# A change to a kernel

A Trainium2 kernel in Tile. Each change is traced through the code before it is run; then its result is given, and at the end why.

## The inputs

From the reference program:

~~~python
D_MODEL = 1024
BATCH = 1
SEQ = 1024
DEPTH = 1
D_MIX = D_MODEL
RET_WIDTH = D_MIX // 2
RET_HEADS = 4
RET_HEAD_DIM = RET_WIDTH // RET_HEADS
RET_CHUNK = 128
ROPE_BASE = 10000.0
SSM_WIDTH = D_MIX - RET_WIDTH
SSM_GROUP = 16
SSM_GROUPS = SSM_WIDTH // SSM_GROUP
SSM_STATE = 64
DT_MIN = 1e-3
DT_MAX = 1e-1
D_FF = 4 * D_MODEL
NORM_EPS = 1e-6
IN_COLS = 4 * RET_WIDTH + SSM_WIDTH
_first_inputs = first_inputs
CTX_LEN = 256
GRID_W = 64
D_SSM = D_MODEL
SSM_HEADDIM = 64
SSM_HEADS = D_SSM // SSM_HEADDIM
SSM_GROUPS_2 = 2
D_STATE = 128
D_CONV = 5
CHUNK = 128
D_POOL = D_MODEL
POOL_WINDOWS = (2, 4, 8, 16)
POOL_GROUP = D_POOL // len(POOL_WINDOWS)
D_MIX_2 = D_SSM + D_POOL
D_XBC = D_SSM + 2 * SSM_GROUPS_2 * D_STATE
D_IN_PROJ = D_SSM + D_XBC + 2 * SSM_HEADS + D_POOL
D_FF_2 = 4 * D_MODEL
EPS = 1e-6
IN_SPLITS = (D_SSM, D_SSM + D_XBC, D_SSM + D_XBC + 2 * SSM_HEADS)
_first_inputs_2 = second_inputs
_narrow_inputs = second_inputs
_drawn_inputs = setup_inputs
def setup_inputs(seed=0):
    out = dict(first_inputs(seed))
    for name, value in second_inputs(seed + 1).items():
        if name != "x":
            out[name + "_2"] = value
    return out
def setup_inputs(seed=0):
    import zlib
    import numpy as np
    out = dict(_drawn_inputs(seed))
    spreads = {}
    factors = {}
    for name, (base, spread) in spreads.items():
        noise = np.random.default_rng([zlib.crc32(name.encode()), seed]).standard_normal(out[name].shape)
        drawn = base * np.exp(spread * noise) if base else spread * noise
        out[name] = __import__('jax').numpy.asarray(drawn.astype(out[name].dtype))
    for name, factor in factors.items():
        out[name] = (out[name] * factor).astype(out[name].dtype)
    return out
~~~

## The kernel

This version passes the check below. Parts that the changes do not touch are left out, as marked.

~~~python
import math
from contextlib import ExitStack
import concourse.bass as bass
import concourse.tile as tile
from concourse import mybir
F32 = mybir.dt.float32
BF16 = mybir.dt.bfloat16
F32R = mybir.dt.float32r
I32 = mybir.dt.int32
AF = mybir.ActivationFunctionType
ALU = mybir.AluOpType
MULT, ADD, SUB = ALU.mult, ALU.add, ALU.subtract
P = 128
MAGIC = float(1.5 * 2**23)
EPS = 1e-6
NH = 4
E = mybir.EngineType
NP2 = 28
NP4 = 5
NR = 14
S5_LAG = 2
PACE = 125.0
WINDOWS = (2, 4, 8, 16)
def flat(ap):
    return ap.rearrange("p a b -> p (a b)")
class Pipe:
    def __init__(self, makers, period=1):
        self.makers, self.period, self.tick, self.active = list(makers), period, 0, []
    def step(self):
        if self.makers and self.tick % self.period == 0:
            self.active.append([self.makers.pop(0)(), None])
        self.tick += 1
        self.advance(self.active)
    def advance(self, some):
        for a in list(some):
            a[1] = next(a[0], self)
            if a[1] is self:
                self.active.remove(a)
    def drain(self, last=""):
        while self.makers or any(a[1] != last for a in self.active):
            if self.makers:
                self.active.append([self.makers.pop(0)(), None])
            self.advance([a for a in self.active if a[1] != last])
    def one(self):
        self.advance(self.active[:1])
    def busy(self):
        return bool(self.active or self.makers)
class Kern:
    def __init__(self, tc, ctx, A, out, dbg=None):
        self.tc, self.nc, self.A, self.out, self.dbg = tc, tc.nc, A, out, dbg or {}
# ... lines 51 to 53 left out
        self.cst = e(tc.tile_pool(name="cst", bufs=1))
        self.wp = e(tc.tile_pool(name="wp", bufs=1))
        self.ap = e(tc.tile_pool(name="act", bufs=1))
        self.bp = e(tc.tile_pool(name="big", bufs=1))
        self.dr = e(tc.tile_pool(name="dr", bufs=1, space=bass.MemoryType.DRAM))
        self.psp = e(tc.tile_pool(name="ps", bufs=1, space=bass.MemoryType.PSUM))
        nc = self.nc
        self.ident = self.const("ident", [P, P])
        self.mhalf = self.cst.tile([P, 16], F32, name="mhalf")
        nc.vector.memset(self.mhalf, -0.5)
        self.x1 = self.dr.tile([8, P, 1024], F32, name="x1d")
        self.x2 = self.dr.tile([8, P, 1024], F32, name="x2d")
        self.x3 = self.dr.tile([8, P, 1024], F32, name="x3d")
        self.hc_d = self.dr.tile([P, 8, 256], F32, name="hc_d")
        self.ada_d = self.dr.tile([8, 1024], F32, name="ada_d")
    def const(self, name, shape, pool=None):
        t = (pool or self.cst).tile(shape, F32, name="c_" + name)
        self.nc.sync.dma_start(t, self.A[name])
        return t
    def dump(self, name, ap):
        if name in self.dbg:
            self.nc.sync.dma_start(self.dbg[name], ap)
    def row(self, src, n, pool, tag=None, bufs=1):
        t = pool.tile([P, n], F32, tag=tag or "row", name="row", bufs=bufs)
        self.nc.sync.dma_start(t, src.to_broadcast([P, n]))
        return t
    def small(self, n=1):
        return self.cst.tile([P, 16], F32, tag="small", name="small", bufs=12)[:, 0:n]
    def big(self, name, shape=None):
        return self.bp.tile(shape or [P, 1024], F32, tag="p4", name=name, bufs=4)
    def ps(self, tag="mm"):
        bufs = {"mm": 3, "tr": 2, "aux": 3}[tag]
        return self.psp.tile([P, 512], F32, tag=tag, name="ps_" + tag, bufs=bufs)
    def wunit(self, src, eng=None):
        nc = self.nc
        w = src.shape[-1]
        raw = self.wp.tile([P, 1024], F32, tag="raw", name="raw", bufs=2)[:, 0:w]
        nc.sync.dma_start(raw, src)
        hi = self.wp.tile([P, 1024], F32R, tag="whi", name="whi", bufs=5)
        lo = self.wp.tile([P, 1024], F32R, tag="wlo", name="wlo", bufs=5)
        nc.scalar.copy(hi[:, 0:w], raw)
        (eng or nc.vector).tensor_tensor(lo[:, 0:w], raw, hi[:, 0:w].bitcast(F32), SUB)
        return hi, lo
    def actT(self):
        return (self.ap.tile([P, 8, 512], F32R, tag="ah", name="ah", bufs=2),
                self.ap.tile([P, 8, 512], F32R, tag="al", name="al", bufs=2))
    def mm3(self, ps, ah, al, bh, bl, first, last):
        mm = self.nc.tensor.matmul
        mm(ps, ah, bh, start=first, stop=False)
        mm(ps, ah, bl, start=False, stop=False)
        mm(ps, al, bh, start=False, stop=last)
    def split(self, hi, lo, src):
        self.nc.scalar.copy(hi, src)
        self.nc.vector.tensor_tensor(lo, src, hi.bitcast(F32), SUB)
    def rstd(self, ss, n, out=None):
        c = ss.shape[1]
        ms = self.small(c)
        self.nc.vector.tensor_scalar(ms, ss, 1.0 / n, EPS, MULT, ADD)
        r = self.small(c) if out is None else out
        self.nc.gpsimd.tensor_tensor(r, ms, self.mhalf[:, 0:c], ALU.pow)
        return r
    def sumsq(self, src, junk):
        ss = self.small(1)
        self.nc.scalar.activation(junk, src, AF.Square, accum_out=ss)
        return ss
    def transposes(self, src, dst_hi, dst_lo, tok, k0=0, nk=8):
        nc = self.nc
        for q in range(nk // 4):
            ps = self.ps("tr").rearrange("p (a b) -> p a b", b=P)
            for j in range(4):
                c = (4 * q + j) * P
                nc.tensor.transpose(ps[:, j], src[:, c:c + P], self.ident)
            ks = slice(k0 + 4 * q, k0 + 4 * q + 4)
            self.split(dst_hi[:, ks, tok], dst_lo[:, ks, tok], ps)
    def norm_T(self, src, pool, a_row, sh_row, xT, t):
        nc = self.nc
        h = pool.tile([P, 1024], F32, tag="p4", name="nh", bufs=3)
        r = self.rstd(self.sumsq(src, h), 1024)
        nc.vector.scalar_tensor_tensor(h, src, r, a_row, MULT, MULT)
        if sh_row is not None:
            (nc.vector if t % 2 else nc.gpsimd).tensor_tensor(h, h, sh_row, ADD)
        hi, lo = xT
        self.transposes(h, hi, lo, slice(t * P, t * P + P))
    def mark(self, first):
        bb = self.nc.cur_bb.bb.instructions
        want = {E.DVE, E.Activation} if first else {E.PE}
        todo = set(want)
        for i in reversed(bb):
            if i.engine in todo:
                self.anchor[i.engine] = i.name
                todo.discard(i.engine)
                if not todo:
                    break
    def side(self, step):
        n0 = len(self.nc.cur_bb.bb.instructions)
        step()
        for i in self.nc.cur_bb.bb.instructions[n0:]:
            a = self.anchor.get(i.engine)
            if a is not None:
                self.tc.add_manual_dep(i, a, mybir.DependencyInfo(mybir.DependencyClass.NoSync,
                                                                  mybir.DependencyReason.DATA), reason="side")
    def half(self, bg):
        if bg is not None:
            self.mark(False)
            self.side(bg)
    def stationary(self, unit, xT, ps, c0=0, nk=8, n=512, bg=None):
        wh, wl = unit
        xh, xl = xT
        for kt in range(nk):
            if kt == nk // 2:
                self.half(bg)
            c = slice(c0 + kt * P, c0 + kt * P + P)
            self.mm3(ps[:, 0:n], wh[:, c], wl[:, c], xh[:, kt, 0:n], xl[:, kt, 0:n], kt == 0, kt == nk - 1)
    def moving(self, src, xTs, evac, n=512, bg=None, units=None):
        units = units or [self.wunit(src[i]) for i in range(4)]
        for t in range(8):
            self.mark(True)
            xh, xl = xTs[t // 4]
            tok = slice((t % 4) * P, (t % 4) * P + P)
            ps = self.ps("mm")[:, 0:n]
            for kt in range(8):
                if kt == 4:
                    self.half(bg)
                wh, wl = units[kt // 2]
                c = slice((kt % 2) * n, (kt % 2) * n + n)
                self.mm3(ps, xh[:, kt, tok], xl[:, kt, tok], wh[:, c], wl[:, c], kt == 0, kt == 7)
            self.mark(False)
            evac(t, ps)
            yield
    def ffn(self, xTs, w1, w2, pool, finish, fin, side=None, last=""):
# ... lines 184 to 186 left out
        def tick():
            if fin.busy():
                fin.step()
        def ff1(units, h):
            out = []
            for u in units:
                self.mark(True)
                ps = self.ps("mm")
                self.stationary(u, xTs[h], ps, bg=tick)
                self.mark(False)
                r = pool.tile([P, 512], F32, tag="r", name="r", bufs=2)
                nc.scalar.activation(r, ps, AF.Relu)
                nc.gpsimd.tensor_tensor(r, r, r, MULT)
                hh = pool.tile([P, 512], F32R, tag="hh", name="hh", bufs=4)
                hl = pool.tile([P, 512], F32R, tag="hl", name="hl", bufs=4)
                self.split(hh, hl, r)
                out.append((hh, hl))
                self.side(tick)
            return out
        def ff2(b, h, hid, ws, ts=range(4)):
            for t in (4 * h + i for i in ts):
                if b == 0:
                    acc[t] = pool.tile([P, 1024], F32, tag=f"acc{t}", name=f"acc{t}", bufs=1)
                tok = slice((t % 4) * P, (t % 4) * P + P)
                self.mark(True)
                for n in range(2):
                    ns = slice(n * 512, n * 512 + 512)
                    ps = self.ps("aux" if n else "mm")
                    for i in range(2):
# ... lines 216 to 253 left out
    def pexp(self, pool, x, out, minus1=None, tag="p2", bufs=None):
        bufs = bufs or NP2
        v = self.nc.vector
        n = x.shape[1]
        def T(nm, dt=F32):
            return pool.tile([P, n], dt, tag=tag, name="pe_" + nm, bufs=bufs)
        xc, k, r, q = T("xc"), T("k"), T("r"), T("q")
        v.tensor_scalar(xc, x, 88.0, -87.0, ALU.min, ALU.max)
        v.tensor_scalar(k, xc, 1.0 / math.log(2.0), MAGIC, MULT, ADD)
        v.tensor_scalar(k, k, MAGIC, None, SUB)
        v.scalar_tensor_tensor(r, k, -0.693359375, xc, MULT, ADD)
        v.scalar_tensor_tensor(r, k, 2.12194440e-4, r, MULT, ADD)
# ... lines 266 to 277 left out
    def psincos(self, pool, b, sin, cos, cosm1, tag="p2"):
        v = self.nc.vector
        n, bufs = b.shape[1], NP2
        def T(nm):
            return pool.tile([P, n], F32, tag=tag, name="pe_" + nm, bufs=bufs)
        k, r, z, q = T("k"), T("r"), T("xc"), T("q")
        v.tensor_scalar(k, b, 1.0 / (2 * math.pi), MAGIC, MULT, ADD)
        v.tensor_scalar(k, k, MAGIC, None, SUB)
        c1 = 6.28125
        c2 = float(int((2 * math.pi - c1) * 2**22) / 2**22)
# ... lines 288 to 306 left out
    def cmul(self, eng, outr, outi, ar, ai, br, bi, t):
        eng.tensor_tensor(outr, ar, br, MULT)
        eng.tensor_tensor(t, ai, bi, MULT)
        eng.tensor_tensor(outr, outr, t, SUB)
        eng.tensor_tensor(outi, ar, bi, MULT)
        eng.tensor_tensor(t, ai, br, MULT)
        eng.tensor_tensor(outi, outi, t, ADD)
    def prenorm_u(self, p, xTs, U_d, params, nxt):
        nc, A = self.nc, self.A
        row = []
        T = lambda nm, dt=F32, n=512: p.tile([P, n], dt, tag="p2", bufs=NP2, name=nm)
        def load(t):
            if t < 4:
                b = self.big("x")
                nc.sync.dma_start(b, A["x"][t])
                x = [b[:, 0:512], b[:, 512:1024]]
            else:
                x = [T("x"), T("x")]
                for i in range(2):
                    nc.sync.dma_start(x[i], A["x"][t][:, 512 * i:512 * i + 512])
            if not row:
                for i in range(2):
                    row.append(T("grow"))
                    nc.sync.dma_start(row[i], A["norm_mix_pre"][:, 512 * i:512 * i + 512].to_broadcast([P, 512]))
            return x
        def norm(x, t):
            ss = self.small(2)
            for i in range(2):
                nc.scalar.activation(T("junk", BF16), x[i], AF.Square, accum_out=ss[:, i:i + 1])
            s = self.small(1)
            nc.vector.tensor_tensor(s, ss[:, 0:1], ss[:, 1:2], ADD)
            r = self.rstd(s, 1024)
            yield
            for i in range(2):
                nc.vector.scalar_tensor_tensor(x[i], x[i], r, row[i], MULT, MULT)
            yield
            for i in range(2):
                self.transposes(x[i], *xTs[t // 4], slice((t % 4) * P, (t % 4) * P + P), 4 * i, 4)
        xs = [load(t) for t in range(4)]
        units = [self.wunit(A["w_u"][ct], nc.gpsimd) for ct in range(4)]
        first = Pipe([lambda t=t: norm(xs[t], t) for t in range(4)])
        first.drain()
        xs += [load(t) for t in range(4, 8)]
        ud = U_d.rearrange("(s c) g n -> s c g n", c=16)
        rest = Pipe([lambda t=t: norm(xs[t], t) for t in range(4, 8)])
        step = lambda: rest.step() if rest.busy() else None
        uTs = [self.big("uT", [P, 8, P]) for ct in range(4)]
        for h in range(2):
            for ct in range(4):
                self.mark(True)
                ps = self.ps("mm")
                self.stationary(units[ct], xTs[h], ps, bg=step)
                self.mark(False)
                if h:
                    nxt.append(self.wunit(A["w_v"][ct]))
                nc.scalar.copy(uTs[ct][:, :, 64 * h:64 * h + 64].rearrange("p s n -> p n s"),
                               ps.rearrange("p (n s) -> p n s", s=8))
                if h:
                    for gl in range(8):
                        nc.sync.dma_start(ud[:, :, ct * 8 + gl].rearrange("s c n -> c s n"),
                                            uTs[ct][gl * 16:gl * 16 + 16])
                self.side(step)
                if h == 1 and ct == 0:
                    self.side(params)
    def s5_params(self, p):
        nc, v = self.nc, self.nc.vector
        A = self.A
        def T(nm, n=32):
            return p.tile([P, n], F32, tag="p2", bufs=NP2, name="s5" + nm)
# ... lines 376 to 390 left out
        sn, cs, cm1 = (T(nm, 256) for nm in ("sn", "cs", "cm1"))
        self.psincos(p, flat(ang), sn, cs, cm1)
        sn, cs, cm1 = (z.rearrange("p (m g) -> p m g", g=32) for z in (sn, cs, cm1))
        t, t2 = T("t", 256), T("t2", 256)
# ... lines 395 to 405 left out
        R = p.tile([P, 32], F32, name="s5R")
# ... lines 407 to 422 left out
        v.tensor_tensor(t[:, 0:32], nr, lim, MULT)
        v.tensor_tensor(qi, qi, t[:, 0:32], SUB)
        v.tensor_tensor(qi, qi, den, MULT)
        mr = p.tile([P, 8, 32], F32, name="s5mr")
        mi = p.tile([P, 8, 32], F32, name="s5mi")
# ... lines 428 to 435 left out
        lrs = p.tile([P, 9, 32], F32, name="s5lrs")
        lin = p.tile([P, 9, 32], F32, name="s5lin")
        v.tensor_scalar(flat(lrs), flat(pw), sgn, None, MULT)
        v.tensor_scalar(flat(lin), flat(pi), -1.0, None, MULT)
        sns = T("sns", 256).rearrange("p (m g) -> p m g", g=32)
        v.tensor_scalar(flat(sns), flat(sn), sgn, None, MULT)
        tabs = []
        for nm, n, first in (("j", 16, 1), ("i", 8, 5)):
            c = p.tile([P, 32, n], F32, name="s5c" + nm)
            s = p.tile([P, 32, n], F32, name="s5s" + nm)
# ... lines 446 to 448 left out
            m, lev = 1, first
            while m < n:
                sh = [P, 32, m]
                cm = cs[:, lev].unsqueeze(2).to_broadcast(sh)
                sm = sns[:, lev].unsqueeze(2).to_broadcast(sh)
                self.cmul(v, c[:, :, m:2 * m], s[:, :, m:2 * m], c[:, :, 0:m], s[:, :, 0:m], cm, sm, tt[:, :, 0:m])
                m, lev = 2 * m, lev + 1
            tabs.append((c, s))
        self.s5 = dict(R=R, mr=mr, mi=mi, lrs=lrs, lin=lin, tabs=tabs)
    def s5_part(self, p, e, U_d, Y_d):
        nc, v, g = self.nc, self.nc.vector, self.nc.gpsimd
        A, s5 = self.A, self.s5
        gs = slice(4 * e, 4 * e + 4)
        def T(nm):
            return p.tile([P, 4, P], F32, tag="p2", bufs=NP2, name="s5" + nm)
        def T4(nm):
            return T(nm).rearrange("p g (s c) -> p g s c", c=16)
        def quads(tag):
            return self.ps(tag).rearrange("p (a b) -> p a b", b=P)
        bc = p.tile([P, 4, 4, 16], F32, tag="s5bc", name="s5bc", bufs=2)
        nc.sync.dma_start(bc, A["s5_bc"][e])
        U = T("U")
        nc.sync.dma_start(U, U_d[:, gs, :])
        def combine(out, x, y, tr, ti, n):
            sh = [P, 4, n, 16]
            bx, by = (z.unsqueeze(2).to_broadcast(sh) for z in (x, y))
            br, bi = (z[:, 0:n, gs].rearrange("p s g -> p g s").unsqueeze(3).to_broadcast(sh) for z in (tr, ti))
            t = p.tile([P, 4, n, 16], F32, tag="s5ct", name="s5ct", bufs=1)
            g.tensor_tensor(t, by, bi, MULT)
            v.tensor_tensor(out, bx, br, MULT)
            v.tensor_tensor(out, out, t, ADD)
        BL = T4("BL")
        combine(BL, bc[:, 0], bc[:, 1], s5["mr"], s5["mi"], 8)
        CL = self.big("s5cl", [P, 4, 9, 16])
        combine(CL, bc[:, 2], bc[:, 3], s5["lrs"], s5["lin"], 9)
        Bb = T4("Bb")
        for i in range(4):
            g.tensor_scalar(Bb[:, i], BL[:, i, 7:8].to_broadcast([P, 8, 16]), 1.0, 0.0, MULT, ADD)
        yield
        ps = quads("tr")
        for i in range(4):
            nc.tensor.transpose(ps[:, i], BL[:, i].rearrange("p s c -> p (s c)"), self.ident)
        MB = T("MB")
        nc.scalar.copy(MB, ps)
        ps = quads("aux")
        for i in range(4):
            nc.tensor.matmul(ps[:, i], Bb[:, i].rearrange("p s c -> p (s c)"),
                             CL[:, i, 0:8].rearrange("p s c -> p (s c)"), start=True, stop=True)
        Rg = T("Rg")
        nc.scalar.copy(Rg, ps)
        To = T("To")
        g.memset(flat(To), 0.0)
        (cj, sj), (ci, si) = s5["tabs"]
        sh = [P, 4, 8, 16]
        bj = lambda z: z[:, gs].unsqueeze(2).to_broadcast(sh)
# ... lines 504 to 509 left out
        v.tensor_tensor(w4(s), bi(si), bj(cj), MULT)
        v.tensor_tensor(c, c, t, SUB)
        v.tensor_tensor(s, s, t2, ADD)
        yield
        for q in range(8):
            nc.sync.dma_start(To[q * 16:q * 16 + 16, :, q * 16:P], Rg[q * 16:q * 16 + 16, :, 0:P - q * 16])
        ps = quads("aux")
        for i in range(4):
            nc.tensor.matmul(ps[:, i], MB[:, i], U[:, i], start=True, stop=True)
        Sa, Sb = T("Sa"), T("Sb")
        nc.scalar.copy(Sa, ps)
        yield
        nc.sync.dma_start(Sb[0:64], Sa[64:128])
# ... lines 523 to 529 left out
        v.tensor_tensor(wa, wa, t, ADD)
        v.tensor_tensor(wb, wb, t2, SUB)
        za, zb = T("za"), T("zb")
        for z, w in ((za, wa), (zb, wb)):
            for i in range(4):
                v.tensor_tensor_scan(z[:, i], s5["R"][:, 4 * e + i:4 * e + i + 1].to_broadcast([P, P]), w[:, i],
                                     0.0, MULT, ADD)
        yield
        X = T("X")
        g.tensor_tensor(za, za, c, MULT)
        v.tensor_tensor(zb, zb, s, MULT)
        for i in range(4):
            v.scalar_tensor_tensor(To[:, i], self.ident, self.s5_d[:, 4 * e + i:4 * e + i + 1], To[:, i], MULT, ADD)
        v.tensor_tensor(X, za, zb, SUB)
        yield
        ps = quads("aux")
        for i in range(4):
            nc.tensor.matmul(ps[:, i], To[:, i], U[:, i], start=True, stop=False)
            nc.tensor.matmul(ps[:, i, 1:P], CL[:, i, 1:9].rearrange("p s c -> p (s c)"), X[:, i, 0:P - 1],
                             start=False, stop=True)
        Y = T("Y")
        nc.scalar.activation(Y, ps, AF.Gelu_apprx_tanh)
        yield
        nc.sync.dma_start(Y_d[:, gs, :], Y)
    def retention_chunk(self, p, n, q, k, v, st, yr):
        nc, d, g = self.nc, self.nc.vector, self.nc.gpsimd
        T = lambda nm: p.tile([P, NH, P], F32, tag="p2", bufs=NP2, name="rt" + nm)
        b3 = lambda ps: ps.rearrange("p (a b) -> p a b", b=P)
        qT, kT = T("qT"), T("kT")
        for src, dst in ((k, kT), (q, qT)):
            ps = b3(self.ps("tr"))
            for h in range(NH):
                nc.tensor.transpose(ps[:, h], src[:, h], self.ident)
            nc.scalar.copy(dst, ps)
        yield
        ps = b3(self.ps("aux"))
        for h in range(NH):
            nc.tensor.matmul(ps[:, h], kT[:, h], qT[:, h], start=True, stop=True)
        sT = T("sT")
        d.tensor_tensor(sT, ps, self.triu.unsqueeze(1).to_broadcast([P, NH, P]), MULT)
        Rp = st["R"]
        if n < 7:
            pR = b3(self.ps("tr"))
            for h in range(NH):
                nc.tensor.matmul(pR[:, h], k[:, h], v[:, h], start=True, stop=True)
            Rn = p.tile([P, NH, P], F32, tag="p2", name="retR", bufs=NP2)
            gc = st["gC"].unsqueeze(2).to_broadcast([P, NH, P])
            if n:
                d.tensor_tensor(Rn, pR, st["R"], ADD)
                g.tensor_tensor(Rn, Rn, gc, MULT)
            else:
                d.tensor_tensor(Rn, pR, gc, MULT)
            st["R"] = Rn
        yield
        po = b3(self.ps("aux"))
        for h in range(NH):
            nc.tensor.matmul(po[:, h], sT[:, h], v[:, h], start=True, stop=(n == 0))
            if n:
                nc.tensor.matmul(po[:, h], qT[:, h], Rp[:, h], start=False, stop=True)
        bs = p.tile([P, NH, 6], F32, tag="bs", name="bs", bufs=2)
        mv = p.tile([P, NH, 2], F32, tag="mv", name="mv", bufs=2)
        for h in range(NH):
            d.bn_stats(bs[:, h], po[:, h])
        for h in range(NH):
            d.bn_aggr(mv[:, h], bs[:, h:h + 1])
        r, m2 = self.small(NH), self.small(NH)
        d.tensor_tensor(r, mv[:, :, 1], st["xi2"], MULT)
        d.tensor_scalar(r, r, EPS, None, ADD)
        g.tensor_tensor(r, r, self.mhalf[:, 0:NH], ALU.pow)
        g.tensor_tensor(r, r, st["xi"], MULT)
        y = T("y")
        for h in range(NH):
            d.tensor_scalar(y[:, h], po[:, h], mv[:, h, 0:1], r[:, h:h + 1], SUB, MULT)
        g.tensor_tensor(y, y, st["gain"], MULT)
        yr[n] = y
    def rope(self, p, ps, t, st):
        nc, d, g = self.nc, self.nc.vector, self.nc.gpsimd
        x = ps.rearrange("p (h j c) -> p h j c", h=NH, j=2)
        T = lambda nm: p.tile([P, NH, 2, 64], F32, tag="p2", bufs=NP2, name="rp" + nm)
# ... lines 609 to 613 left out
        d.tensor_tensor(m(b), m(x), s, MULT)
        g.tensor_tensor(a[:, :, 0], a[:, :, 0], b[:, :, 1], SUB)
        g.tensor_tensor(a[:, :, 1], a[:, :, 1], b[:, :, 0], ADD)
        return a.rearrange("p h j c -> p h (j c)")
    def block1_mix(self, xTs, mixTs):
        nc, d, g = self.nc, self.nc.vector, self.nc.gpsimd
        A = self.A
        U_d = self.dr.tile([P, 32, P], F32, name="U_d")
        Y_d = self.dr.tile([P, 32, P], F32, name="Y_d")
        with self.tc.tile_pool(name="pa", bufs=1, reuse_waits="tile") as p:
            st = {}
            def params():
                self.s5_params(p)
            nxt = []
            self.prenorm_u(p, xTs, U_d, params, nxt)
            self.triu = self.const("triu", [P, P], p)
            st.update(cos=self.const("cos", [P, 8, 64], p), sin=self.const("sin", [P, 8, 64], p),
                      gC=self.const("gC", [P, NH], p), xi=self.const("xi", [P, NH], p),
                      xi2=self.const("xi2", [P, NH], p), vs=self.const("vs", [P, NH], p),
                      gain=self.row(A["ret_gn_gain"], 512, p).rearrange("p (h c) -> p h c", h=NH), R=None)
            self.s5_d = self.const("s5_d", [P, 32], p)
            s5 = Pipe([lambda e=e: self.s5_part(p, e, U_d, Y_d) for e in range(8)], 3)
            ret = Pipe([], 1)
            vt, kt, yr = {}, {}, {}
            def step():
                ret.step()
                n[0] += 1
                if n[0] > S5_LAG:
                    s5.step()
            n = [0]
            def ev(t, ps):
                vt[t] = p.tile([P, NH, P], F32, tag="p2", bufs=NP2, name="v")
                d.tensor_tensor(vt[t], ps.rearrange("p (h c) -> p h c", h=NH),
                                st["vs"].unsqueeze(2).to_broadcast([P, NH, P]), MULT)
            def ek(t, ps):
                kt[t] = self.rope(p, ps, t, st)
            def eq(t, ps):
                q = self.rope(p, ps, t, st)
                ret.makers.append(lambda: self.retention_chunk(p, t, q, kt.pop(t), vt.pop(t), st, yr))
            def eg(t, ps):
                sg = p.tile([P, 512], F32, tag="p2", bufs=NP2, name="sg")
                nc.scalar.activation(sg, ps, AF.Silu)
                g.tensor_tensor(flat(yr[t]), flat(yr[t]), sg, MULT)
            for src, evac, un in (("w_v", ev, nxt), ("w_k", ek, None), ("w_q", eq, None), ("w_gate", eg, None)):
                for _ in self.moving(A[src], xTs, evac, units=un):
                    self.side(step)
            while s5.busy() or ret.busy():
                self.side(step)
            mixTs += [self.actT(), self.actT()]
            for t in range(8):
                hi, lo = mixTs[t // 4]
                self.transposes(flat(yr[t]), hi, lo, slice((t % 4) * P, (t % 4) * P + P), 0, 4)
            yT = [[], []]
            yd = Y_d.rearrange("(t c) g n -> c t g n", c=16)
            for ct in range(4):
                raw = self.big("yraw", [P, 8, P])
                for gl in range(8):
                    nc.sync.dma_start(raw[gl * 16:gl * 16 + 16], yd[:, :, ct * 8 + gl])
                for h in range(2):
                    hi = p.tile([P, 512], F32R, tag="p2", bufs=NP2, name="yhi")
                    lo = p.tile([P, 512], F32R, tag="p2", bufs=NP2, name="ylo")
                    src = raw[:, :, 64 * h:64 * h + 64]
                    v8 = lambda z: z.rearrange("p (n t) -> p t n", t=8)
                    nc.scalar.copy(v8(hi), src)
                    d.tensor_tensor(v8(lo), src, v8(hi).bitcast(F32), SUB)
                    yT[h].append((hi, lo))
            units = [self.wunit(A["w_glu"][ct]) for ct in range(4)]
            for h in range(2):
                for ct, (wh, wl) in enumerate(units):
                    pa, pb = self.ps("mm"), self.ps("mm")
                    for ps, o in ((pb, 4), (pa, 0)):
                        for kt_ in range(4):
                            c = slice((o + kt_) * P, (o + kt_) * P + P)
                            self.mm3(ps, wh[:, c], wl[:, c], yT[h][kt_][0], yT[h][kt_][1], kt_ == 0, kt_ == 3)
                    sg = p.tile([P, 512], F32, tag="p2", bufs=NP2, name="glu")
                    nc.scalar.activation(sg, pb, AF.Sigmoid)
                    d.tensor_tensor(sg, sg, pa, MULT)
                    hi, lo = mixTs[h]
                    self.split(hi[:, 4 + ct], lo[:, 4 + ct], sg)
    def out_proj(self, pool, blocks, mixTs, partial, finish, fin):
        nc = self.nc
        acc = {}
        def evac(n):
            def f(t, ps):
                first = n == 0 or partial is not None
                if first:
                    acc[t] = pool.tile([P, 1024], F32, tag=f"acc{t}", name=f"acc{t}", bufs=1)
                a = acc[t][:, n * 512:n * 512 + 512]
                if partial is not None:
                    nc.sync.dma_start(acc[t], partial[t])
                    nc.vector.tensor_tensor(a, ps, a, ADD)
                else:
                    nc.vector.tensor_copy(a, ps)
                if n == 1:
                    fin.makers.append(lambda: finish(t, acc[t]))
            return f
        for n in range(2) if partial is None else (1,):
            for _ in self.moving(blocks[n], mixTs, evac(n), bg=fin.step):
                self.side(fin.step)
    def finish(self, pool, t, acc, g_row, x_src, x_dst, norm=None):
        nc, d, g = self.nc, self.nc.vector, self.nc.gpsimd
        x = self.big("xin")
        nc.sync.dma_start(x, x_src[t])
        junk = lambda: pool.tile([P, 1024], BF16, tag="araw", name="junk", bufs=2)
# ... lines 718 to 731 left out
        yield "transposes"
        self.transposes(x, *xT(t // 4), slice((t % 4) * P, (t % 4) * P + P))
    def lazy(self, src, pool):
        box = []
        def get():
            if not box:
                box.append(self.row(src, 1024, pool, "rowt", 3))
            return box[0]
        return get
    def lazy_act(self, out):
        def get(h):
            while len(out) <= h:
                out.append(self.actT())
            return out[h]
        return get
    def ada(self, p):
        nc, v = self.nc, self.nc.vector
        A = self.A
        cols = []
        for nm in ("c_col", "cc_col"):
            raw = self.const(nm, [P, 8])
            c = self.cst.tile([P, 8], F32, name="s" + nm)
            nc.scalar.activation(c, raw, AF.Silu)
            cols.append(c)
        gains = {1: "pre_mix_g", 2: "post_mix_g", 4: "pre_mlp_g", 5: "post_mlp_g"}
        jobs = [(jn, cols[0], jn // 2) for jn in range(12)]
        jobs[4:4] = [(jn, cols[1], 6 + jn // 2) for jn in range(4)]
        for jn, c, r in jobs:
            j, n = jn // 2, jn % 2
            ns = slice(n * 512, n * 512 + 512)
            acc = p.tile([P, 512], F32, tag="aacc", name="aacc", bufs=1)
            for kt in range(8):
                w = p.tile([P, 512], F32, tag="araw", name="araw", bufs=2)
# ... lines 765 to 771 left out
            if True:
                ps = self.ps("tr")
                nc.tensor.matmul(ps[0:1], self.ones[:, 0:1], acc, start=True, stop=True)
                b = p.tile([P, 512], F32, tag="r", name="ab", bufs=2)[0:1]
                nc.sync.dma_start(b, A["b_ada"][:, jn * 512:jn * 512 + 512])
                v.tensor_tensor(b, ps[0:1], b, ADD)
                if j in gains:
                    g = p.tile([P, 512], F32, tag="r", name="ag", bufs=2)[0:1]
# ... lines 780 to 787 left out
        for t in range(2):
            x = self.big("cx")
            nc.sync.dma_start(x, A["ctx"][t])
            a_row = self.row(self.ada_d[7:8], 1024, p, "rowt", 3)
            s_row = self.row(self.ada_d[6:7], 1024, p, "rowt", 3)
            h = self.big("ch")
            r = self.rstd(self.sumsq(x, h), 1024)
            v.scalar_tensor_tensor(h, x, r, a_row, MULT, MULT)
            v.tensor_tensor(h, h, s_row, ADD)
            yield
            for q in range(2):
# ... lines 799 to 802 left out
                o = p.tile([P, 4, P], F32, tag="r", name="hcT", bufs=2)
                nc.scalar.copy(o, ps)
                nc.sync.dma_start(self.hc_d[:, 4 * q:4 * q + 4, t * P:t * P + P], o)
            yield
    def z_block(self, n, xTs, pool, tag, bufs, **kw):
        nc = self.nc
        c0, w = (0, 320) if n == 0 else (352 * n - 32, 352)
        def evac(t, ps):
            z = pool.tile([P, 352], F32, tag=tag, name="z", bufs=bufs)[:, 0:w]
            nc.scalar.activation(z, ps[:, 0:w], AF.Silu)
            nc.sync.dma_start(self.z_d[t][:, c0:c0 + w], z)
            if n == 0:
                nc.vector.tensor_copy(self.dtr[:, t + 2], ps[:, 320:352])
        return self.moving(self.A["w_zdt"][n], xTs, evac, 352, **kw)
    def conv_stage(self, pc, xTs, fin):
        nc, d, g = self.nc, self.nc.vector, self.nc.gpsimd
        A = self.A
        self.xs_d = self.dr.tile([10, P, 1024], F32, name="xs_d")
        self.B_d = self.dr.tile([10, P, 256], F32, name="B_d")
        self.bcT_d = self.dr.tile([4, P, 1024], F32, name="bcT_d")
        with self.tc.tile_pool(name="cv", bufs=1, reuse_waits="tile") as p:
            T = lambda: p.tile([P, 352], F32, tag="dtt", name="dt", bufs=10)
            self.dtr = p.tile([P, 10, 32], F32, name="dtr")
            T()
            p.tile([P, 1286], F32, tag="xp", name="xp", bufs=4)
            units = [self.wunit(A["w_zdt"][0][i]) for i in range(4)]
            hcr = []
            for q in range(2):
                hcr.append(p.tile([P, 1286], F32, tag="cy", name="hcr", bufs=3)[:, 0:1024].rearrange(
                    "p (k n) -> p k n", n=256))
                nc.sync.dma_start(hcr[q], self.hc_d[:, 4 * q:4 * q + 4])
            for t, _ in enumerate(self.z_block(0, xTs, p, "dtt", 10, units=units)):
                if t < 4:
                    self.side(fin.one)
                if t == 4:
                    hc = [[self.bp.tile([P, 4, 256], F32R, tag="p4", name="hc", bufs=4) for q in range(2)] for _ in range(2)]
                if t in (5, 6):
                    self.side(lambda: self.split(hc[0][t - 5], hc[1][t - 5], hcr[t - 5]))
            ps = self.ps("aux")
            for i in range(2):
                o = ps[:, 32 * i:32 * i + 32]
                for kt in range(8):
                    wh, wl = units[kt // 2]
                    c = slice((kt % 2) * 352 + 320, (kt % 2) * 352 + 352)
                    xh, xl = (hc[j][kt // 4][:, kt % 4, i * P:i * P + P] for j in range(2))
                    self.mm3(o, xh, xl, wh[:, c], wl[:, c], kt == 0, kt == 7)
# ... lines 849 to 851 left out
            W = 1286
            post = Pipe([lambda: self.dt_stage(pc, p)])
            for group in ((8, 9, 0), (1, 2, 3), (4, 5, 6), (7, 10, 11)):
                units, xps = {}, {}
                for u in group:
                    units[u] = self.wunit(A["w_xbc"][u])
                    xps[u] = xp = p.tile([P, W], F32, tag="xp", name="xp", bufs=4)
                    for c in (0, 258, 1284):
# ... lines 860 to 862 left out
                for h, n, c0 in ((0, 512, 260), (None, 256, 2), (1, 512, 772)):
                    for u in group:
                        if h is None and u in (10, 11):
                            continue
                        self.mark(True)
                        ps = self.ps("mm")
                        if h is None:
                            wh, wl = units[u]
                            for kt in range(8):
                                c = slice(kt * P, kt * P + P)
                                self.mm3(ps[:, 0:n], wh[:, c], wl[:, c], hc[0][kt // 4][:, kt % 4],
                                         hc[1][kt // 4][:, kt % 4], kt == 0, kt == 7)
                        else:
                            self.stationary(units[u], xTs[h], ps)
                        self.mark(False)
                        nc.scalar.copy(xps[u][:, c0:c0 + n], ps[:, 0:n])
                        if c0 == 772:
                            post.makers.append(lambda u=u, xp=xps[u]: self.conv_unit(pc, p, u, xp, cw, cb))
# ... lines 881 to 883 left out
    def conv_unit(self, pc, p, u, xp, cw, cb):
        nc, d = self.nc, self.nc.vector
        y = p.tile([P, 1286], F32, tag="cy", name="cy", bufs=3)[:, 0:1282]
# ... lines 887 to 894 left out
        if u < 10:
            tok = p.tile([P, 8, P], F32, tag="tok", name="tok", bufs=2)
            ctok = p.tile([P, 2, P], F32, tag="ctok", name="ctok", bufs=2)
# ... lines 898 to 908 left out
    def dt_stage(self, pc, p):
        nc, d, g = self.nc, self.nc.vector, self.nc.gpsimd
        A = self.A
        N = 320
        T = lambda nm: p.tile([P, 352], F32, tag="dtt", name="dt" + nm, bufs=10)[:, 0:N]
# ... lines 914 to 929 left out
        dt = pc.tile([P, 10, 32], F32, name="dt")
        d.tensor_tensor(flat(dt), q, m, ADD)
        al = self.row(A["a_log"], 32, p, "alog")
        a = p.tile([P, 32], F32, name="aneg")
# ... lines 934 to 936 left out
        S = self.ssd = dict(dt=dt)
        tril, ones = self.const("tril", [P, P], p), p.tile([P, P], F32, name="ones2")
# ... lines 939 to 944 left out
        for i in range(2):
            r = p.tile([P, 10, 16], F32, tag="dAi", name="dAi", bufs=2)
# ... lines 947 to 949 left out
            K = lambda nm: pc.tile([P, 10, 16], F32, name=f"{nm}{i}")
# ... lines 951 to 958 left out
        for i in range(2):
            pt = self.ps("tr")
            nc.tensor.transpose(pt[:, 0:P], flat(cs[i][:, 2:10]), self.ident)
            rt = p.tile([P, P], F32, tag="acsT", name="acsT", bufs=2)
# ... lines 963 to 965 left out
        dd = pc.tile([P, 10, 16], F32, name="dtdiff")
        d.tensor_tensor(dd, dt[:, :, 0:16], dt[:, :, 16:32], SUB)
        S.update(nc0=cs[0], cs1=cs[1], ex=ex, w=w, dec=dec, dd=dd)
    def ssd_parts(self, p):
        nc, d, g = self.nc, self.nc.vector, self.nc.gpsimd
        S = self.ssd
        h64 = lambda z: z.rearrange("p (h c) -> p h c", c=64)
        hb = lambda z: z.unsqueeze(2).to_broadcast([P, z.shape[1], 64])
        def T(nm):
            return p.tile([P, 1024], F32, tag="p4", name="sd" + nm, bufs=NP4)
        def R(nm):
            return p.tile([P, 4, P], F32, tag="p2", name="sd" + nm, bufs=NR)
# ... lines 978 to 981 left out
        def load(ci):
            xs = p.tile([P, 1024], F32, tag="xs", name="xs", bufs=2)
            nc.sync.dma_start(xs, self.xs_d[ci])
            B = p.tile([P, 256], F32, tag="Bt", name="Bt", bufs=3)
            nc.sync.dma_start(B, self.B_d[ci])
            return xs, B
# ... lines 988 to 1001 left out
        def fwd(c, j):
# ... lines 1003 to 1005 left out
            if j == 0:
                C = cur[c] = dict(y=self.big("y"), sB=self.big("sB"))
                nc.sync.dma_start(C["sB"], self.sb_d[c])
                C["xs"], C["B"] = load(ci)
                C["bcT"] = p.tile([P, 4, P], F32, tag="bcT", name="bcT", bufs=2)
                nc.sync.dma_start(C["bcT"], self.bcT_d[:, :, c * P:c * P + P].rearrange("k p t -> p k t"))
            C = cur[c]
# ... lines 1013 to 1020 left out
            if j == 0:
                CB = C["CB"] = p.tile([P, 2, P], F32, tag="CB", name="CB", bufs=2)
# ... lines 1023 to 1028 left out
            E = rows[1]
            D = R("D")
# ... lines 1031 to 1041 left out
            CB = C["CB"]
            if j == 0:
                tmp = p.tile([P, 2, P], F32, tag="CBd", name="CBd", bufs=1)
                cbd, coef = self.small(2), p.tile([P, 16], F32, tag="coef", name="coef", bufs=2)
# ... lines 1046 to 1058 left out
            o = p.tile([P, 2, 256], F32, tag="p2", name="yo", bufs=NR)
# ... lines 1060 to 1094 left out
    def advance(self, p, k, ci, xw, B):
# ... lines 1096 to 1098 left out
        n = p.tile([P, 1024], F32, tag="p4", name="sds", bufs=NP4)
# ... lines 1100 to 1110 left out
    def block2_mix(self, xTs, yTs, fin):
        nc, d, g = self.nc, self.nc.vector, self.nc.gpsimd
        A = self.A
        self.rows_d = self.dr.tile([2, P, P], F32, name="rows_d")
        self.sb_d = self.dr.tile([8, P, 1024], F32, name="sb_d")
        self.y_d = self.dr.tile([8, P, 1024], F32, name="y_d")
        self.z_d = self.dr.tile([8, P, 1024], F32, name="z_d")
        self.u_d = self.dr.tile([8, P, 1024], F32, name="u_d")
        with self.tc.tile_pool(name="pc", bufs=1, reuse_waits="tile") as pc:
            self.triu2 = self.const("triu", [P, P], pc)
            self.conv_stage(pc, xTs, fin)
            with self.tc.tile_pool(name="sd", bufs=1, reuse_waits="tile") as p:
                states, fwd = self.ssd_parts(p)
                ssd = Pipe(states + fwd)
                total, n = len(ssd.makers) + 8, [0.0, 0]
                def bg(part):
                    n[0] += part
                    while n[1] < min(total, n[0] * total / PACE):
                        ssd.step()
                        n[1] += 1
# ... lines 1131 to 1134 left out
                for c0 in (4, 0):
                    units = [self.wunit(A["w_u2"][ct]) for ct in range(c0, c0 + 4)]
                    for h in range(2):
                        for i in range(4):
                            self.mark(True)
                            ps = self.ps("mm")
                            self.stationary(units[i], xTs[h], ps, bg=us)
                            self.mark(False)
                            u = p.tile([P, 512], F32, tag="p2", name="u2", bufs=NR)
# ... lines 1144 to 1150 left out
    def y_tile(self, t, yTs):
        if t % 4 == 0:
            yTs.append(self.actT())
        y = self.big("yg")
        self.nc.sync.dma_start(y, self.y_d[t])
        self.transposes(y, *yTs[-1], slice((t % 4) * P, (t % 4) * P + P))
    def pool_prep(self, p):
        nc, d, g = self.nc, self.nc.vector, self.nc.gpsimd
        self.dpool = {}
        for gi, w in reversed(list(enumerate(WINDOWS))):
            rc = self.row(self.A["rcnt"][gi:gi + 1], 1024, p, "rc", 1)
            for kt in range(2):
                u = p.tile([P, 16, 64], F32, tag="bu", name="bu", bufs=8)
# ... lines 1164 to 1166 left out
                bx = [p.tile([P, 2048], F32, tag="bx", name="bx", bufs=4) for _ in range(2)]
# ... lines 1168 to 1193 left out
    def pool_mm(self, p, h, gi, pmT, psc, wts):
        nc, d = self.nc, self.nc.vector
        hi, lo = pmT
        x = p.tile([P, 4, 512], F32R, tag="bx", name="dhl", bufs=4)
# ... lines 1198 to 1209 left out
    def out_y(self, yTs, pmTs):
        nc = self.nc
        A = self.A
        self.part_d = self.dr.tile([8, P, 1024], F32, name="part_d")
        with self.tc.tile_pool(name="py", bufs=1, reuse_waits="tile") as p:
            psc = self.const("pool_scale", [P, 8], p)
            prep = self.pool_prep(p)
            def evac(n, add=False):
                def f(t, ps):
                    o = p.tile([P, 512], F32, tag="po", name="po", bufs=2)
                    dst = self.part_d[t][:, n * 512:n * 512 + 512]
                    if add:
                        nc.sync.dma_start(o, dst)
                        nc.vector.tensor_tensor(o, o, ps, ADD)
                    else:
                        nc.scalar.copy(o, ps)
                    nc.sync.dma_start(dst, o)
                return f
# ... lines 1228 to 1233 left out
            for t, _ in enumerate(self.moving(A["w_o2y"][1], yTs, evac(1), bg=step)):
                if t == 1:
                    for i in range(2):
                        raw = self.wp.tile([P, 1024], F32, tag="raw", name="raw", bufs=2)
                        nc.sync.dma_start(raw, A["w_pool"][i])
                        w = p.tile([P, 2048], F32R, tag="bx", name="wpool", bufs=4)
# ... lines 1240 to 1249 left out
    def run(self):
        nc, tc, A = self.nc, self.tc, self.A
        self.ones = self.cst.tile([P, 1], F32, name="ones")
        nc.vector.memset(self.ones, 1.0)
        xTs = [self.actT(), self.actT()]
        mixTs = []
        self.block1_mix(xTs, mixTs)
        hTs, cTs, yTs, pmTs, mTs = [], [], [], [], []
        with tc.tile_pool(name="pb", bufs=1, reuse_waits="tile") as pb:
# ... lines 1259 to 1273 left out
        with tc.tile_pool(name="pd", bufs=1, reuse_waits="tile") as pd:
# ... lines 1275 to 1284 left out
    def early_tags(self, p, ada):
        for tag, dt, n in (("hh", F32R, 4), ("hl", F32R, 4), ("r", F32, 2)) + (
                (("araw", F32, 2), ("aacc", F32, 1)) if ada else ()):
            p.tile([P, 512], dt, tag=tag, name=tag, bufs=n)
def _stationary(w):
    import numpy as np
    k, n = w.shape
    return np.ascontiguousarray(w.reshape(k // P, P, n // P, P).transpose(2, 1, 0, 3)).reshape(n // P, P, k)
def _moving(w, b=512):
    import numpy as np
    k, n = w.shape
    a = w.reshape(k // 256, 2, P, n // b, b).transpose(3, 0, 2, 1, 4)
    return np.ascontiguousarray(a).reshape(n // b, k // 256, P, 2 * b)
def prepare(I):
    import numpy as np
    I = {k: np.asarray(v) for k, v in I.items()}
    f = np.float32
    R = {}
# ... lines 1303 to 1327 left out
    R["log_dt"] = cc(np.tile(I["ssm_log_dt"][0][None], (P, 1)))
# ... lines 1329 to 1332 left out
    R["s5_d"] = cc(np.tile(I["ssm_d"][0].reshape(32, 16).T, (8, 1)))
# ... lines 1334 to 1367 left out
def kernel(**inputs):
# ... lines 1369 to 1372 left out
    A = {k: nc.dram_tensor("in_" + k, v.shape, mybir.dt.from_np(v.dtype), kind="ExternalInput").ap()
         for k, v in arrays.items()}
    out = nc.dram_tensor("out", (8, P, 1024), F32, kind="ExternalOutput").ap()
# ... lines 1376 to 1381 left out
~~~

## The check

Each version is built for the chip and then run in the instruction-level simulator with its race detector on. The run must end, and the outputs must be finite and agree with the reference within bounds. A version can fail by a data race, a semaphore race, a deadlock, NaN or inf, wrong values, a read of memory that it has not written, or a refusal by the build. The simulator fills memory that was never written with NaN and refuses most reads of bytes that still belong to an earlier tile. Tile gives a tile its slot at its first write; tiles of one tag take their slots in the order in which the code first writes them, while other ready work may be reordered; a deadlock over slots is found when the kernel is built. The race detector takes semaphore waits and drains, with what follows from them, as order. Queue order serves between TensorE's matmuls and transposes, except in the row-tile case below; on another engine it does not order a compute instruction's write after an earlier compute instruction's read, whatever the distance. It also counts as data races, when nothing orders them, two engines on one PSUM bank and 32-partition quadrant, reads included; two matmuls from different row tiles of one tiling mode into one bank and quadrant; and two Pool instructions in which different Q7 cores both read or both write the same 16 partitions, the cores being counted from each operand's start partition. A wait on an engine's compute instruction covers its earlier compute instructions. Most reads of SBUF or PSUM bytes last written under another tensor's name are refused, padding included.

## Change 1, to the kernel above

~~~diff
--- before.py
+++ after.py
@@ -18,7 +18,8 @@
 NP2 = 28
 NP4 = 5
 NR = 14
-S5_LAG = 2
+S5_LAG = 4
+S5_PERIOD = 6
 PACE = 125.0
 WINDOWS = (2, 4, 8, 16)
 def flat(ap):
@@ -455,7 +456,7 @@
                 m, lev = 2 * m, lev + 1
             tabs.append((c, s))
         self.s5 = dict(R=R, mr=mr, mi=mi, lrs=lrs, lin=lin, tabs=tabs)
-    def s5_part(self, p, e, U_d, Y_d):
+    def s5_part(self, p, e, U_d, Y_d, yT):
         nc, v, g = self.nc, self.nc.vector, self.nc.gpsimd
         A, s5 = self.A, self.s5
         gs = slice(4 * e, 4 * e + 4)
@@ -551,6 +552,23 @@
         nc.scalar.activation(Y, ps, AF.Gelu_apprx_tanh)
         yield
         nc.sync.dma_start(Y_d[:, gs, :], Y)
+        if e % 2 == 0:
+            return
+        yield
+        raw = self.big("yraw", [P, 8, P])
+        yd = Y_d.rearrange("(t c) g n -> c t g n", c=16)
+        for gl in range(8):
+            nc.sync.dma_start(raw[gl * 16:gl * 16 + 16], yd[:, :, e // 2 * 8 + gl])
+        yield
+        yield
+        for h in range(2):
+            hi = p.tile([P, 512], F32R, tag="p2", bufs=NP2, name="yhi")
+            lo = p.tile([P, 512], F32R, tag="p2", bufs=NP2, name="ylo")
+            src = raw[:, :, 64 * h:64 * h + 64]
+            v8 = lambda z: z.rearrange("p (n t) -> p t n", t=8)
+            nc.scalar.copy(v8(hi), src)
+            v.tensor_tensor(v8(lo), src, v8(hi).bitcast(F32), SUB)
+            yT[h].append((hi, lo))
     def retention_chunk(self, p, n, q, k, v, st, yr):
         nc, d, g = self.nc, self.nc.vector, self.nc.gpsimd
         T = lambda nm: p.tile([P, NH, P], F32, tag="p2", bufs=NP2, name="rt" + nm)
@@ -624,7 +642,7 @@
             st = {}
             def params():
                 self.s5_params(p)
-            nxt = []
+            nxt, yT = [], [[], []]
             self.prenorm_u(p, xTs, U_d, params, nxt)
             self.triu = self.const("triu", [P, P], p)
             st.update(cos=self.const("cos", [P, 8, 64], p), sin=self.const("sin", [P, 8, 64], p),
@@ -632,14 +650,18 @@
                       xi2=self.const("xi2", [P, NH], p), vs=self.const("vs", [P, NH], p),
                       gain=self.row(A["ret_gn_gain"], 512, p).rearrange("p (h c) -> p h c", h=NH), R=None)
             self.s5_d = self.const("s5_d", [P, 32], p)
-            s5 = Pipe([lambda e=e: self.s5_part(p, e, U_d, Y_d) for e in range(8)], 3)
+            s5 = Pipe([lambda e=e: self.s5_part(p, e, U_d, Y_d, yT) for e in range(8)], S5_PERIOD)
             ret = Pipe([], 1)
             vt, kt, yr = {}, {}, {}
+            def turn(t):
+                self.transposes(flat(yr[t]), *mixTs[t // 4], slice((t % 4) * P, (t % 4) * P + P), 0, 4)
+            def half():
+                n[0] += 1
+                if n[0] > S5_LAG and s5.busy():
+                    s5.step()
             def step():
                 ret.step()
-                n[0] += 1
-                if n[0] > S5_LAG:
-                    s5.step()
+                half()
             n = [0]
             def ev(t, ps):
                 vt[t] = p.tile([P, NH, P], F32, tag="p2", bufs=NP2, name="v")
@@ -655,28 +677,17 @@
                 nc.scalar.activation(sg, ps, AF.Silu)
                 g.tensor_tensor(flat(yr[t]), flat(yr[t]), sg, MULT)
             for src, evac, un in (("w_v", ev, nxt), ("w_k", ek, None), ("w_q", eq, None), ("w_gate", eg, None)):
-                for _ in self.moving(A[src], xTs, evac, units=un):
+                for t, _ in enumerate(self.moving(A[src], xTs, evac, units=un, bg=half)):
                     self.side(step)
+                    if src == "w_gate" and t == 3:
+                        mixTs.append(self.actT())
+                    if src == "w_gate" and t > 3:
+                        self.side(lambda: turn(t - 4))
             while s5.busy() or ret.busy():
                 self.side(step)
-            mixTs += [self.actT(), self.actT()]
-            for t in range(8):
-                hi, lo = mixTs[t // 4]
-                self.transposes(flat(yr[t]), hi, lo, slice((t % 4) * P, (t % 4) * P + P), 0, 4)
-            yT = [[], []]
-            yd = Y_d.rearrange("(t c) g n -> c t g n", c=16)
-            for ct in range(4):
-                raw = self.big("yraw", [P, 8, P])
-                for gl in range(8):
-                    nc.sync.dma_start(raw[gl * 16:gl * 16 + 16], yd[:, :, ct * 8 + gl])
-                for h in range(2):
-                    hi = p.tile([P, 512], F32R, tag="p2", bufs=NP2, name="yhi")
-                    lo = p.tile([P, 512], F32R, tag="p2", bufs=NP2, name="ylo")
-                    src = raw[:, :, 64 * h:64 * h + 64]
-                    v8 = lambda z: z.rearrange("p (n t) -> p t n", t=8)
-                    nc.scalar.copy(v8(hi), src)
-                    d.tensor_tensor(v8(lo), src, v8(hi).bitcast(F32), SUB)
-                    yT[h].append((hi, lo))
+            mixTs.append(self.actT())
+            for t in range(4, 8):
+                turn(t)
             units = [self.wunit(A["w_glu"][ct]) for ct in range(4)]
             for h in range(2):
                 for ct, (wh, wl) in enumerate(units):
~~~

### Trace

1. The diff, hunk by hunk.
 - Constants: `S5_LAG` 2 to 4, new `S5_PERIOD = 6`.
 - `s5_part`: takes `yT`. Odd parts gain a yield, eight loads from `Y_d` into `raw` (`big`, tag "p4", 4 slots), two yields, then four tiles of tag "p2" (`yhi`, `ylo` for h = 0, 1) appended to `yT`.
 - `block1_mix` head: `yT` is created before the loops.
 - Stepping: `Pipe(..., S5_PERIOD)`, `turn(t)`, and `half()`, which counts `n[0]` and steps `s5`; `step()` calls `ret.step()` and `half()`.
 - `moving` loop: `bg=half`; `mixTs.append(self.actT())` at w_gate t = 3; `turn(t - 4)` for t > 3.
 - Tail: the old `yT` block goes; the second `actT` and `turn(4..7)` stay after the loop.

2. Ticks. `moving` calls `half(bg)` at kt == 4 and the caller steps after each yield, so `n[0]` grows by two per t. With G = 8·(projection index) + t, the mid-group tick has n = 2G+1 and the step tick n = 2G+2. The first s5 tick is n = 5 (G = 2). Part e starts at n = 6e+5 and makes advance i at n = 6e+4+i. Part 7 starts at n = 47 and ends at 56, below the last n of 64, so all parts finish inside the projections.

3. Is `Y_d` complete when an odd part reads it? Part e stores its groups in advance 7, and `yd[:, :, e // 2 * 8 + gl]` covers groups 8(e//2) to 8(e//2)+7, those of parts e-1 and e. Part e-1 stored six ticks earlier; part e stores one advance before. Tile tracks those DRAM accesses and waits. Closed.

4. Does `mixTs[0]` overwrite `xTs[0]` too soon? Tags "ah" and "al" have two slots, both held by `xTs`. At w_gate t = 3 the matmuls on `xTs[0]` are all written, and the first write is in `turn(0)` at t = 4. Retention chunk 0 starts at w_q t = 0 and sets `yr[0]` at t = 2, and `eg(0)` has gated it. `turn(4..7)` write `mixTs[1]` after the last read of `xTs[1]`. The immediate call in `side` binds t correctly. Closed.

5. Do s5 matmuls in the middle of an accumulation disturb its bits? The interrupted group uses an "mm" tile; the s5 groups use "tr" and "aux". Each PSUM tile is [P, 512] F32, a whole bank, 3+2+3 = 8 banks. The Trainium skill's PSUM page says a first matmul clears bits only over its own 2 KiB bank, so the open group keeps its sum.

6. Tag "p4": `CL` lives from advance 1 to 6, `raw` from 8 to 10. At advances 8 to 10 of an odd part the next part is at 2 to 4. That is two live big tiles against four slots, the four `uT` tiles having been drained to `U_d` first. No shortage.

7. Tag "p2" has `NP2 = 28` slots. How long do the moved `yT` tiles live? They are read by the GLU matmuls after all projections, so each odd part pins four from its advance 10: n = 20, 32, 44, 56 for e = 1, 3, 5, 7. That makes 4, 8, 12, 16 pinned. Formerly they were first written after `yr` was transposed.

8. Live "p2" tiles of one part, from the printed lines:
 - after advance 1: U, BL, Bb (3);
 - after advance 2: U, MB, Rg, To, c, s (6);
 - after advance 3: U, To, c, s, Sa (5), since Rg went into To and MB into the matmul;
 - within advance 4: U, To, c, s, Sa, Sb, wa, wb, t, t2 (some writes are left out, but these names appear on both sides); at its end U, To, c, s, za, zb (6);
 - after advance 5: U, To, X (3); after advance 6: Y.

9. First trip, n = 8 (G = 3): four v tiles plus about 10 of part 0 is 14. Fits. At G = 9, n = 20: v 8, k 2, `yT` 4 from part 1, then part 2 in advance 4 with up to 10, in all 24. Fits.

10. Last k tile, G = 15. `vt` holds 8 tiles, popped only in `eq`. `kt` holds 8, since `rope` returns a "p2" tile. At the mid-group tick n = 31, part 4 makes advance 3. After the evacuation the live set is 8 + 8 + 4 (`yT` of part 1) + 5 (U, To, c, s, Sa of part 4) = 25.

11. The step tick n = 32 follows. `ret` has no maker yet, as w_q has not begun. `advance` walks `active` in order, so part 3 comes first, in advance 10. It writes hi, lo for h = 0 (27), hi for h = 1 (28), then lo for h = 1, the 29th. Every slot is taken. Part 4 would then want Sb, wa, wb, t and t2 as well, taking the demand to 34.

12. Can any of the 28 be freed without a later "p2" tile?
 - The v tiles need `sT`, made from `kT` and `qT`, later tiles of the tag.
 - The k tiles need the transpose into `kT` and the chunk that follows `q`, itself a rope tile.
 - The `yT` tiles need the GLU matmuls, whose "mm" tiles come after those of w_q and w_gate; those are evacuated into "p2" tiles.
 - Sa, c and s feed `wa`, `wb`, t and t2. U and To are held until the output matmul, which needs X.
 All of these are first written after the blocked `ylo`, and tiles of one tag are first written in code order. Reordering other ready work cannot help, so the wait is circular.

13. Does the count agree with the passing code? There, at G = 15, v and k make 16 and no `yT` exists. With period 3, advance 5 of one part leaves 3, and advance 2 of the next peaks at 8: 27. The first retention chunk reaches about 28. So 28 just suffices for the old lifetimes, and the eight `yT` tiles pinned early have no room. Period 6 lowers the overlap of parts, but not by eight at this point.

14. Weighing: ordering through `Y_d`, the activation slots and the PSUM banks close. The "p2" demand is fixed by the code's order, reaching 29 and then 34 against 28 at the end of w_k, on every schedule. The forecast is that the build finds a slot deadlock before any value can be computed.

Verdict before the run: it deadlocks (chance of passing: 5 in 100).

### Result

The version deadlocked.

~~~text
DeadlockException: Deadlock detected!
Tile s5ct_2005 (needed by I-2006, InstTensorTensor from kernel.py::478) is waiting for a slot of tag 's5ct' (without tag= or offset=, a tile's tag is its name) of pool 'pa' (bufs=1); all of that tag's slots are held by s5ct_2000.
Tile ps_mm_2192 (needed by I-2193, InstMatmult from kernel.py::103) is waiting for a slot of tag 'mm' of pool 'ps' (bufs=3); all of that tag's slots are held by ps_mm_1890, ps_mm_1971, ps_mm_2087.
Tile yhi_1907 (needed by I-1909, InstTensorCopy from kernel.py::569) is waiting for a slot of tag 'p2' of pool 'pa' (bufs=28); all of that tag's slots are held by rpa_1366, rpa_1449, rpa_1510, rpa_1579, rpa_1653, rpa_1706, rpa_1775, rpa_1858, s5Sa_1843, s5Sb_1844, s5To_1796, s5U_1746, s5c_1798, s5s_1799, v_1044, v_1093, v_1158, v_1228, v_1277, v_902, v_929, v_975, yhi_1470, yhi_1474, yhi_1903, ylo_1471, ylo_1475, ylo_1904.
Tile s5bc_2728 (needed by I-2729, InstDMACopy from kernel.py::470) is waiting for a slot of tag 's5bc' (without tag= or offset=, a tile's tag is its name) of pool 'pa' (bufs=2); all of that tag's slots are held by s5bc_1995, s5bc_2335.
Tile raw_2870 (needed by I-2871, InstDMACopy from kernel.py::92) is waiting for a slot of tag 'raw' (without tag= or offset=, a tile's tag is its name) of pool 'wp' (bufs=2); all of that tag's slots are held by raw_2858, raw_2864.
Tile whi_2860 (needed by I-2862, InstTensorCopy from kernel.py::95) is waiting for a slot of tag 'whi' (without tag= or offset=, a tile's tag is its name) of pool 'wp' (bufs=5); all of that tag's slots are held by whi_1868, whi_1874, whi_1880, whi_1886, whi_2854.
If the tiles on a line above must be live at the same time, raise bufs= for their tag or give some of them another tag.
  line 1387, in kernel: with tile.TileContext(nc) as tc:
~~~

## Trying a fix

Steps 7 and 12 hold the fault. The `yhi_1907` line shows 28 `p2` slots filled: eight `v`, eight `rpa`, six of an s5 part (`Sb` included), three `yhi`, three `ylo`. The repair must write the `yT` tiles only after retention has released `v` and `k`.

~~~diff
--- before.py
+++ after.py
@@ -457,5 +457,5 @@
             tabs.append((c, s))
         self.s5 = dict(R=R, mr=mr, mi=mi, lrs=lrs, lin=lin, tabs=tabs)
-    def s5_part(self, p, e, U_d, Y_d, yT):
+    def s5_part(self, p, e, U_d, Y_d, yT, yr):
         nc, v, g = self.nc, self.nc.vector, self.nc.gpsimd
         A, s5 = self.A, self.s5
@@ -556,4 +556,6 @@
             return
         yield
+        while len(yr) < 8:
+            yield
         raw = self.big("yraw", [P, 8, P])
         yd = Y_d.rearrange("(t c) g n -> c t g n", c=16)
@@ -651,5 +653,5 @@
                       gain=self.row(A["ret_gn_gain"], 512, p).rearrange("p (h c) -> p h c", h=NH), R=None)
             self.s5_d = self.const("s5_d", [P, 32], p)
-            s5 = Pipe([lambda e=e: self.s5_part(p, e, U_d, Y_d, yT) for e in range(8)], S5_PERIOD)
+            s5 = Pipe([lambda e=e: self.s5_part(p, e, U_d, Y_d, yT, yr) for e in range(8)], S5_PERIOD)
             ret = Pipe([], 1)
             vt, kt, yr = {}, {}, {}
~~~

The eighth `yr` appears at w_gate t = 1, when all `v` and `k` are consumed. Eight `yr`, sixteen `yT` and one `sg` make 25 of 28. Three `raw` tiles plus the `CL` of part 7 fill the four `p4` slots exactly, and the order in `yT` is kept. The main risk is the overlap of s5 with early retention, near 28; it should be no worse than in the passing version. Space is unchanged. Chance of passing: 80 in 100.

The patched version passed the check.

The run confirms that the kernel builds and is right once the splits wait for `len(yr) < 8` to turn false; it was not run on a chip. It tests neither the forecast's count of 25 nor the `p4` count. The patch cures the fault by shortening the lifetimes. That is not the only possible repair, as "must" suggests: the message also names a larger `bufs=` or another tag for some of the tiles. Parts 1, 3 and 5 give up their early `raw` loads and splits, which now come in w_gate, still inside the projections.

## Why change 1 failed

The rule, from the statement of the check and the message, is that tiles of one tag are first written in code order, and a slot returns only after its tile's last use. Before change 1 the `yhi` and `ylo` lines ran after the projections and the transposes of `yr`, when v and k were gone.

On a chip. The build stops while the instructions are being ordered, so no program exists and nothing reaches a chip.

The trace in hindsight. The forecast was right. Steps 10 and 12 decided it: v, k, early `yT` and a live s5 part exceed 28 with a circular wait.

Step 11 is false in detail. "lo for h = 1, the 29th": the 29th is `yhi_1907`, the h = 1 hi tile. "Part 4 would then want Sb": `s5Sb_1844` already holds a slot. "The step tick n = 32": `yhi_1903` is numbered after `whi_1886` and `ps_mm_1890`, so it falls in w_q's first group, n = 33. Step 7's "n = 20, 32, 44, 56" carries the same error, one tick early throughout. Step 12's "blocked `ylo`" is the hi tile `yhi_1907`, and step 14's "at the end of w_k" should be the start of w_q. The likely source is a yield in the left-out lines of `s5_part` after Sb's copy, which the advance numbers of steps 2, 3, 6, 8, 9 and 13 also leave out.

Step 13's "about 28" was a guess. The failed build did not reach the matters of steps 3 to 5; the patched version keeps those lines and passed, which agrees with their outcome in the simulator.

To carry over. When work is moved earlier into a loop, add up the tiles of its tag that are live at the fullest point, counting the moved tiles until their last reader. Then check whether any holder can be freed without a later tile of the same tag.
